# A change to a kernel

A Trainium2 kernel in Tile for eight cores. Each change is traced through the code before it is run; then its result is given, and at the end why.

## The inputs

From the reference program:

~~~python
D_MODEL = 1024
BATCH = 1
SEQ = 1024
DEPTH = 1
D_ATTN = D_MODEL // 2
HEAD_DIM_A = 64
N_HEADS_A = D_ATTN // HEAD_DIM_A
DILATED_BRANCHES = ((128, 1), (512, 4), (2048, 16))
BAND_BLOCK = 128
D_MLSTM = D_MODEL // 2
N_HEADS_M = 4
HEAD_DIM_M = D_MLSTM // N_HEADS_M
CONV_WIDTH = 4
MLSTM_CHUNK = 128
D_MIX = D_ATTN + D_MLSTM
PROJ_WIDTHS = (D_ATTN, D_ATTN, D_ATTN, D_MLSTM, D_MLSTM, D_MLSTM, N_HEADS_M, N_HEADS_M)
N_EXPERTS = 32
TOP_K = 4
D_EXPERT = D_MODEL
SWIGLU_LIMIT = 7.0
SWIGLU_ALPHA = 1.702
MOE_BLOCK = 128
DEEPNORM_ALPHA = (2 * DEPTH) ** 0.25
DEEPNORM_BETA = (8 * DEPTH) ** -0.25
LN_EPS = 1e-5
RMS_EPS = 1e-6
kernel_name = "hymba_dilated_mlstm_moe_deepnorm"
~~~

The reference program's inputs, by name, type and shape, before any split over the cores:

~~~text
x: bfloat16 [1, 1024, 1024]
w_in: bfloat16 [1, 1024, 3080]
conv_w: bfloat16 [1, 4, 512]
conv_b: bfloat16 [1, 512]
w_mq: bfloat16 [1, 4, 128, 128]
w_mk: bfloat16 [1, 4, 128, 128]
b_igate: bfloat16 [1, 4]
b_fgate: bfloat16 [1, 4]
mnorm_g: bfloat16 [1, 512]
w_out: bfloat16 [1, 1024, 1024]
ln1_g: bfloat16 [1, 1024]
ln1_b: bfloat16 [1, 1024]
w_router: bfloat16 [1, 1024, 32]
b_router: bfloat16 [1, 32]
w_gate: bfloat16 [1, 32, 1024, 1024]
b_gate: bfloat16 [1, 32, 1024]
w_up: bfloat16 [1, 32, 1024, 1024]
b_up: bfloat16 [1, 32, 1024]
w_down: bfloat16 [1, 32, 1024, 1024]
b_down: bfloat16 [1, 32, 1024]
ln2_g: bfloat16 [1, 1024]
ln2_b: bfloat16 [1, 1024]
~~~

## The kernel

This version passes the check below. Parts that the changes do not touch are left out, as marked.

~~~python
import numpy as np
import concourse.bass as bass
from concourse import mybir
from concourse.replica_groups import PhysicalAddress, get_dma_mask_from_physical, logical_to_physical_core_id
BF = mybir.dt.bfloat16
F32 = mybir.dt.float32
U32 = mybir.dt.uint32
I32 = mybir.dt.int32
CAP = 256
SYNC = mybir.DependencyInfo(mybir.DependencyClass.Sync, mybir.DependencyReason.SCHED_ONLY)
ALU = mybir.AluOpType
ACT = mybir.ActivationFunctionType
# ... lines 13 to 67 left out
def kernel(tc, ins, outs):
# ... lines 69 to 83 left out
    with tc.sbuf_pool(name="wpool", bufs=4) as wpool, tc.sbuf_pool(name="keep", bufs=1) as keep, tc.sbuf_pool(name="b16", bufs=2) as b16p:
# ... lines 85 to 94 left out
        idb = idt[:]
# ... lines 96 to 171 left out
        for o, nm, k in ((0, "b_gate", 32), (32, "b_up", 32), (64, "b_down", 32), (96, "mnorm_g", 4), (100, "ln1_g", 8), (108, "ln1_b", 8),
                         (116, "conv_w", 4), (120, "conv_b", 1)):
            src = ins[nm][0]
# ... lines 175 to 192 left out
        def xpose(t):
            p = ps(BF, [128, 8, 128])
            for d in range(8):
                nc.tensor.transpose(p[:, d, :], xs[:, t, 128 * d:128 * d + 128], idb)
# ... lines 197 to 210 left out
        nc.tensor.transpose(pcol[:], rows[:], idb)
# ... lines 212 to 230 left out
        def score(o, q, k, mask, first):
            nc.tensor.matmul(o, idb, mask, start=first, stop=False, skip_group_check=True)
# ... lines 233 to 266 left out
        mm_ = tc.manual_schedule(engines={mybir.EngineType.PE, mybir.EngineType.DVE, mybir.EngineType.Activation})
# ... lines 268 to 275 left out
        for w in range(4):
            nc.vector.tensor_scalar(dg[:, w, :], idb, cols[:, 116 + w:117 + w], None, ALU.mult)
# ... lines 278 to 280 left out
        for tl, nm in ((g1, "ln1_g"), (b1, "ln1_b")):
            nc.sync.dma_start(out=tl[:], in_=ins[nm][0].partition_broadcast(128))
        wts = {}
        def load_w(i, pool, parts=((0, 4), (4, 8))):
            e, nm = i // 3, ("w_gate", "w_up", "w_down")[i % 3]
            if (e, nm) not in wts:
                wts[e, nm] = pool.tile([128, 8, 1024], BF, name="wt", tag="b16" if pool is b16p else "wt")
            return [nc.sync.dma_start(out=wts[e, nm][:, a:b, :], in_=ins[nm][0, e, 128 * a:128 * b, :].rearrange("(k p) c -> p k c", p=128))
# ... lines 289 to 301 left out
        nc.vector.tensor_tensor(sel, idb[0:48, 0:16], idb[0:48, 16:32], ALU.add)
        nc.vector.tensor_tensor(sel, sel, idb[0:48, 32:48], ALU.add)
# ... lines 304 to 309 left out
        def gates_lf(pg):
            nc.vector.tensor_scalar(gi, pg[:, :, bass.ds(hd, 1)].squeeze(2), bigf[:, 0:1], None, ALU.add)
            nc.vector.tensor_scalar(gf, pg[:, :, bass.ds(hd + 4, 1)].squeeze(2), bigf[:, 1:2], None, ALU.add)
# ... lines 313 to 317 left out
            nc.vector.tensor_tensor_scan(lfp[:, 1:8], lf[:, 0:7], zer[:].to_broadcast([128, 7]), 0.0, ALU.add, ALU.add)
# ... lines 319 to 329 left out
        def gates_rows():
            p = ps()
            nc.tensor.matmul(p[0:48, 0:128], T3, idb, start=True, stop=True)
# ... lines 333 to 340 left out
        def conv(h):
# ... lines 342 to 349 left out
            nc.vector.scalar_tensor_tensor(xcT[:, hs], pc[:], cols[:, 120:121], sg[:], ALU.add, ALU.mult)
# ... lines 351 to 358 left out
        def vtok_a():
            p1 = ps(BF, [128, 8, 128])
            for t in range(8):
                nc.tensor.transpose(p1[:, t, :], vT[:, 128 * t:128 * t + 128], idb)
            nc.scalar.copy(va[:, 0, :, 0:64], p1[:, :, 0:64])
            return p1
        def vtok_b():
            p2 = ps(BF, [128, 2, 8, 64])
            for r in range(4):
                for b in range(2):
                    nc.tensor.transpose(p2[:, 0, 2 * r + b, :], vT[0:64, bass.ds(r + 512 * b, 128, step=4)], idb[0:64, 0:64])
            for b in range(8):
                nc.tensor.transpose(p2[:, 1, b, :], vT[0:64, bass.ds(b, 128, step=8)], idb[0:64, 0:64])
# ... lines 372 to 395 left out
        def bpost2(hh):
            for h in (hh,):
                Xh = s2p.tile([128, 4, 128], F32, name="X", tag="s2")
                Rh = s2p.tile([128, 4, 128], F32, name="R", tag="s2")
                for c in range(4):
                    nc.vector.scalar_tensor_tensor(Xh[:, c, :], mTf, bj[:, 4 * h + c:4 * h + c + 1], Bb[:, 4 * h + c, :], ALU.add, ALU.subtract)
# ... lines 402 to 418 left out
        def maxrow(h):
            p = ps()
            for b in range(4):
                nc.tensor.matmul(p[0:1, 128 * b:128 * b + 128], mtb[:, 4 * h + b:4 * h + b + 1], idb, start=b == 0, stop=b == 3, skip_group_check=True)
# ... lines 423 to 456 left out
        def S(g):
            cur, tot = groups[g]
            p = ps()
            for (kk, qq, mm, vt, outsl, n), off in cur:
                score(p[:, off:off + n], kk, qq, mm, off == 0)
# ... lines 462 to 464 left out
        def PV(g):
            cur, pt = groups[g]
            for (kk, qq, mm, vt, outsl, n), off in cur:
# ... lines 468 to 521 left out
        def state(h):
# ... lines 523 to 525 left out
            for c in range(4 * h, min(7, 4 * h + 4)):
                if c == 0:
                    nc.vector.tensor_copy(C[:, 1, :], p[:, 0, :])
                else:
                    nc.vector.scalar_tensor_tensor(C[:, c + 1, :], C[:, c, :], dcol[:, c:c + 1], p[:, c % 4, :], ALU.mult, ALU.add)
# ... lines 531 to 547 left out
        def router_pe():
# ... lines 549 to 552 left out
            nc.vector.tensor_tensor(cbr[:], pgb[:, 32:64], brt[:], ALU.add)
# ... lines 554 to 576 left out
        mm_ = tc.manual_schedule(engines={mybir.EngineType.PE, mybir.EngineType.DVE, mybir.EngineType.Activation, mybir.EngineType.Pool})
# ... lines 578 to 655 left out
        def busy(n, src):
            for i in range(n):
                nc.tensor.matmul(warm[:], idb, src, start=True, stop=True, skip_group_check=True)
        mm_ = tc.manual_schedule(engines={mybir.EngineType.PE})
# ... lines 660 to 671 left out
        mm_ = tc.manual_schedule(engines={mybir.EngineType.PE, mybir.EngineType.DVE, mybir.EngineType.Activation})
# ... lines 673 to 684 left out
        for dma in zeros + load_w(4, b16p, ((2, 5),)):
            tc.add_manual_dep(dma.ins, sqis[0].ins.name, SYNC, reason="the exchange of the features goes first")
# ... lines 687 to 705 left out
        def resid(h):
            hs = slice(512 * h, 512 * h + 512)
            nc.vector.scalar_tensor_tensor(z[:, hs], xo[:, hs], ALPHA, pys[h][:], ALU.mult, ALU.add)
        def ztr(h):
            pt_ = ps(F32, [128, 4, 128])
            for d in range(4):
                nc.tensor.transpose(pt_[:, d, :], z[:, 512 * h + 128 * d:512 * h + 128 * d + 128], idf)
            nc.scalar.copy(hT[:, 4 * h:4 * h + 4], pt_[:])
        pl = ps(F32, [128, 32])
        def router(h):
            for d in range(4 * h, 4 * h + 4):
                nc.tensor.matmul(pl[:], hT[:, d, :], gwr[:, d, :], start=d == 0, stop=d == 7)
        wout(0, 0)
        wout(1, 0)
        wout(0, 1)
        resid(0)
        nc.vector.bn_stats(st1[:, 0, :], z[:, 0:512])
        wout(1, 1)
        ztr(0)
        resid(1)
        nc.vector.bn_stats(st1[:, 1, :], z[:, 512:1024])
        ztr(1)
        router(0)
        router(1)
        mv1 = mx_.tile([128, 2], F32, name="mv1")
        nc.vector.bn_aggr(mv1[:], st1[:].rearrange("p a b -> p (a b)"))
        rstd1 = mx_.tile([128, 1], F32, name="rstd1")
        nc.scalar.activation(rstd1[:], mv1[:, 1:2], ACT.Ln, bias=epsl[:])
        nc.scalar.activation(rstd1[:], rstd1[:], ACT.Exp, scale=-0.5)
        nmu = mx_.tile([128, 1], F32, name="nmu")
        nc.vector.tensor_scalar(nmu[:], mv1[:, 0:1], -1.0, None, ALU.mult)
        zg1 = hres
        lg = mx_.tile([128, 32], F32, name="lg")
        v8 = mx_.tile([128, 8], F32, name="v8")
        H = [slice(512 * h, 512 * h + 512) for h in range(2)]
        nc.vector.scalar_tensor_tensor(zg1[:, H[0]], z[:, H[0]], mv1[:, 0:1], g1[:, H[0]], ALU.subtract, ALU.mult)
        nc.vector.scalar_tensor_tensor(hb[:, H[0]], zg1[:, H[0]], rstd1[:], b1[:, H[0]], ALU.mult, ALU.add)
        nc.vector.scalar_tensor_tensor(lg[:], cg[:], nmu[:], pl[:], ALU.mult, ALU.add)
        nc.vector.scalar_tensor_tensor(lg[:], lg[:], rstd1[:], cbr[:], ALU.mult, ALU.add)
        nc.vector.max(v8[:], lg[:])
        nm = mx_.tile([128, 1], F32, name="nm")
        nc.vector.tensor_scalar(nm[:], v8[:, 0:1], -1.0, None, ALU.mult)
        ex = mx_.tile([128, 32], F32, name="ex")
        last_exp = nc.scalar.activation(ex[:], lg[:], ACT.Exp, bias=nm[:])
        nc.scalar.preload_act_table_set("sigmoid_and_others")
        nc.vector.scalar_tensor_tensor(zg1[:, H[1]], z[:, H[1]], mv1[:, 0:1], g1[:, H[1]], ALU.subtract, ALU.mult)
        gsum = mx_.tile([128, 1], F32, name="gsum")
        nc.vector.scalar_tensor_tensor(gts[:], lg[:], v8[:, 3:4], ex[:], ALU.is_ge, ALU.mult, accum_out=gsum[:])
        nc.vector.reciprocal(gsum[:], gsum[:])
        last_g = nc.vector.tensor_scalar(gts[:], gts[:], gsum[:], None, ALU.mult)
        nc.vector.scalar_tensor_tensor(hb[:, H[1]], zg1[:, H[1]], rstd1[:], b1[:, H[1]], ALU.mult, ALU.add)
        nc.vector.scalar_tensor_tensor(hres[:], zg1[:], rstd1[:], b1[:], ALU.mult, ALU.add)
        mm_.__exit__(None, None, None)
        dump("gts", gts[:])
        dump("h", hres[:])
        nc.gpsimd.tensor_copy(V[:], vals)
        s2c.__exit__(None, None, None)
        ptp.__exit__(None, None, None)
        f4c.__exit__(None, None, None)
        b2c.__exit__(None, None, None)
        mix.__exit__(None, None, None)
        poc.__exit__(None, None, None)
        psc.__exit__(None, None, None)
        with tc.sbuf_pool(name="w2", bufs=1) as w2, tc.sbuf_pool(name="moe", bufs=1) as mo, tc.sbuf_pool(name="moe2", bufs=2) as mo2, \
                tc.sbuf_pool(name="sp", bufs=3) as sp, \
                tc.psum_pool(name="psg", bufs=2) as psg, tc.psum_pool(name="psd", bufs=4) as psd, tc.psum_pool(name="pst", bufs=2) as pst:
            NE = (mybir.EngineType.PE, mybir.EngineType.DVE, mybir.EngineType.Activation)
            bias3 = mo.tile([128, 96], F32, name="bias3")
            nc.scalar.copy(bias3[:], cols[:, 0:96])
            nc.scalar.activation(bias3[:, 32:64], cols[:, 32:64], ACT.Identity, bias=1.0)
            def wb(e):
                return lambda j, t: wts[e, ("w_gate", "w_up", "w_down")[j]][:, :, 128 * t:128 * t + 128], lambda j, t: bias3[:, 32 * j + 8 * e + t:32 * j + 8 * e + t + 1]
            gw = mo.tile([128, 8, CAP], BF, name="gw")
            uw = mo.tile([128, 8, CAP], BF, name="uw")
            sw = mo.tile([128, 8, CAP], BF, name="sw")
            yw = mo.tile([128, 8, CAP], BF, name="yw")
            for tl in (gw, uw):
                nc.scalar.mul(tl[:].rearrange("p a b -> p (a b)"), cb[:, 1024:3072], 0.0)
            xg = [mo.tile([128, 1024], BF, name=f"xg{k}") for k in range(8)]
            G4 = mo.tile([128, 8, 4], F32, name="G4")
            M4 = mo.tile([128, 8, 4], BF, name="M4")
            pos = mo.tile([128, 8, 4], F32, name="pos")
            gat = mo.tile([128, 8], F32, name="gat")
# ... lines 789 to 795 stand in the diff
                for i in range(n):
                    nc.tensor.matmul(warm2[:, 0:w], idb, cb[:, 0:w], start=True, stop=True, skip_group_check=True)
            def slots(S, pidx, e, h, k0):
                for r in range(8):
                    nc.tensor.matmul(pidx, S[:, r, 128 * h:128 * h + 128], V[:, r, e, :], start=(r == 0 and h == 0), stop=r == 7,
                                     skip_group_check=True)
                    if e < 2 and h == 0:
                        busy2(1, 192)
            def index(sx, ixo, n=2):
                nc.vector.tensor_tensor(ixo, sx[:, 0:n, 0], sx[:, 0:n, 1], ALU.add)
            def index2(sx, ixo, iso, gto, ac, n=2):
                nc.vector.tensor_tensor(gto, sx[:, 0:n, 2], sx[:, 0:n, 3], ALU.add)
                nc.vector.scalar_tensor_tensor(ac, sx[:, 0:n, 4], 1.0, slot_neg[:, 0:n], ALU.subtract, ALU.mult)
                nc.vector.tensor_tensor(iso, ac, ixo, ALU.add)
            with tc.collective(replica_groups=GROUPS, shared_outs=[gall[:], hall[0:1024, :]], sems=3) as cc:
                i0 = cc.remote_dma_broadcast_einops(hall[0:1024, 0:384], hb[:, 0:384], remote_sem=cc.sems[2], repeat="R p c -> S (R p) c")
                i1 = cc.remote_dma_broadcast_einops(gall[:], gts[:], remote_sem=cc.sems[0], repeat="R p c -> S p R c")
                i2 = cc.remote_dma_broadcast_einops(hall[0:1024, 384:1024], hb[:, 384:1024], remote_sem=cc.sems[1], repeat="R p c -> S (R p) c")
                cc.wait_inc(cc.sems[0], i1, acquire=[gall[:]])
                cc.wait_inc(cc.sems[2], i0, acquire=[hall[0:1024, 0:384]])
                cc.wait_inc(cc.sems[1], i2, acquire=[hall[0:1024, 384:1024]])
            man = tc.manual_schedule(engines=set(NE) | {mybir.EngineType.Pool})
            man.__enter__()
            m4 = nc.vector.tensor_scalar(M4[:], gall[:, :, bass.ds(pid * 4, 4)], 0.0, None, ALU.is_gt)
            nc.vector.tensor_copy(G4[:], gall[:, :, bass.ds(pid * 4, 4)])
            for dma in load_w(4, b16p, ((5, 8),)):
                tc.add_manual_dep(dma.ins, m4.ins.name, SYNC, reason="the exchange of h goes first")
            pp = pst.tile([128, 8, 4], F32, name="pp", tag="pst")
            nc.tensor.matmul(pp[:], tri_s, M4[:], start=True, stop=False, skip_group_check=True)
            for r in range(7):
                nc.tensor.matmul(pp[:, r + 1:8, :], ones_b, M4[:, r:r + 1, :].to_broadcast([128, 7 - r, 4]), start=False, stop=r == 6, skip_group_check=True)
            pcn = pst.tile([1, 4], F32, name="pcn", tag="pst")
            for r in range(8):
                nc.tensor.matmul(pcn[:], ones_b[:, 0:1], M4[:, r, :], start=r == 0, stop=r == 7)
            nc.vector.scalar_tensor_tensor(pos[:], pp[:], 1.0, M4[:], ALU.add, ALU.mult)
            nc.gpsimd.tensor_copy(V[:, :, :, 2], G4[:])
            nc.gpsimd.tensor_tensor(V[:, :, :, 3], G4[:], V[:, :, :, 2], ALU.subtract)
            def onehot(e, S, r0, r1, eng=nc.vector):
                for r in range(r0, r1):
                    eng.tensor_scalar(S[:, r, :], iota_c, pos[:, r, e:e + 1], None, ALU.is_equal)
            def find(e, S, sx):
                pidx = psd.tile([128, 2, 5], F32, name="pidx", tag="psd")
                for h in range(2):
                    slots(S, pidx[:, h, :], e, h, 0)
                return lambda: nc.vector.tensor_copy(sx[:], pidx[:])
            def locate(e, sx):
                sl = slice(2 * e, 2 * e + 2)
                index(sx, ix[:, sl])
                index2(sx, ix[:, sl], ixs[:, sl], gat[:, sl], acol[:, sl])
            def new_S():
                return sp.tile([128, 8, CAP], BF, name="S"), mo2.tile([128, 2, 5], F32, name="sx")
            def gather(k):
                return nc.gpsimd.indirect_dma_start(out=xg[k][:], out_offset=None, in_=hall[:, :],
# ... lines 849 to 867 stand in the diff
            def gu(W3, bias, t, xgT, W, rr, pre=(), post=()):
                p = psg.tile([128, 2, CAP], F32, name="pg", tag="psg")
                for j in range(2):
                    for d in range(8):
                        nc.tensor.matmul(dyn(p[:, j, 0:W], rr, "PE"), W3(j, t)[:, d], dyn(xgT[:, d, 0:W], rr, "PE"),
                                         start=(j == 0 and d == 0), stop=d == 7, skip_group_check=True)
                g, u, s = gw[:, t, 0:W], uw[:, t, 0:W], sw[:, t, 0:W]
                for f in pre:
                    f()
                nc.vector.tensor_scalar(dyn(g, rr, "DVE"), dyn(p[:, 0, 0:W], rr, "DVE"), bias(0, t), 7.0, ALU.add, ALU.min)
                nc.scalar.activation(dyn(u, rr, "ACT"), dyn(p[:, 1, 0:W], rr, "ACT"), ACT.Identity, bias=bias(1, t))
                nc.scalar.activation(dyn(s, rr, "ACT"), dyn(g, rr, "ACT"), ACT.Sigmoid, scale=1.702)
                for f in post:
                    f()
            def pair(t0, t1, W):
                g, u, s = gw[:, t0:t1, 0:W], uw[:, t0:t1, 0:W], sw[:, t0:t1, 0:W]
                return (lambda: nc.vector.tensor_scalar(u, u, -6.0, 8.0, ALU.max, ALU.min),
                        lambda: nc.vector.tensor_tensor(u, u, g, ALU.mult),
                        lambda: nc.vector.tensor_tensor(s, s, u, ALU.mult))
            def gate_up(W3, bias, xgT, W, rr, mid=lambda t: None, last=lambda: None):
                p01, p23, p45, p6, p7 = (pair(a, b, W) for a, b in ((0, 2), (2, 4), (4, 6), (6, 7), (7, 8)))
                pre = {2: p01[:1], 4: p23[:1], 6: p45[:1], 7: p6[:1]}
                post = {2: p01[1:2], 3: p01[2:], 4: p23[1:2], 5: p23[2:], 6: p45[1:2], 7: (p45[2], p6[1])}
                for t in range(8):
                    gu(W3, bias, t, xgT, W, rr, pre.get(t, ()), post.get(t, ()))
                    mid(t)
                last()
                for f in (p7[0], p6[2], p7[1], p7[2]):
                    f()
            def dn(W3, bias, dts, W, rr):
                pd = {}
                def mm(dt, ts):
                    if dt not in pd:
                        pd[dt] = psd.tile([128, 512], F32, name="pd", tag="psd")
                    for t in ts:
                        nc.tensor.matmul(dyn(pd[dt][:, 0:W], rr, "PE"), W3(2, dt)[:, t], dyn(sw[:, t, 0:W], rr, "PE"),
                                         start=t == 0, stop=t == 7)
                def out_(dt):
                    nc.scalar.activation(dyn(yw[:, dt, 0:W], rr, "ACT"), dyn(pd[dt][:, 0:W], rr, "ACT"), ACT.Identity, bias=bias(2, dt))
                for dt in dts[:3]:
                    mm(dt, range(7))
                for dt in dts[:3]:
                    mm(dt, [7])
                    out_(dt)
                for dt in dts[3:]:
                    mm(dt, range(8))
                    out_(dt)
            def fin(e, c, blocks):
                prev = dve = mul = None
                for h, gcol, icol, ye in blocks:
                    p = pst.tile([128, 4, 128], BF, name="pf", tag="pst")
                    for d in range(4):
                        nc.tensor.transpose(p[:, d, :], yw[:, 4 * c + d, 128 * h:128 * h + 128], idb)
                    o = ye[:, 512 * c:512 * c + 512]
                    if h == 0:
                        dve = nc.vector.tensor_scalar(o, p[:].rearrange("p a b -> p (a b)"), gcol, None, ALU.mult)
                    else:
                        mul = nc.scalar.mul(o, p[:].rearrange("p a b -> p (a b)"), gcol)
                    sc = nc.gpsimd.indirect_dma_start(out=ypart[c][:, :], out_offset=bass.IndirectOffsetOnAxis(ap=icol, axis=0),
                                                      in_=o, in_offset=None, compute_op=ALU.add)
                    if prev is not None:
                        tc.declare_no_dep(sc.ins, prev.ins, reason="the two blocks of an expert hold different rows")
                    prev = sc
                return dve, mul
            def blocks(e):
                return [(h, gat[:, 2 * e + h:2 * e + h + 1], ixs[:, 2 * e + h:2 * e + h + 1], xg[2 * e + h]) for h in range(2)]
            S0 = sp.tile([128, 8, CAP], BF, name="S")
            sx0 = mo.tile([128, 2, 5], F32, name="sx0")
            onehot(0, S0, 7, 8, nc.gpsimd)
            onehot(0, S0, 0, 7)
# ... lines 938 to 943 stand in the diff
            locate(0, sx0)
            for k in range(2):
                gather(k)
            S1, sx1 = new_S()
            onehot(1, S1, 0, 8)
            find(1, S1, sx1)()
            locate(1, sx1)
            for k in range(2, 4):
                last_gather = gather(k)
            for dma in load_w(5, b16p):
                tc.add_manual_dep(dma.ins, last_gather.ins.name, SYNC, reason="the gathers go first")
            ixf = mo.tile([128, 1], U32, name="ixf")
            ixsf = mo.tile([128, 1], U32, name="ixsf")
            gatf = mo.tile([128, 1], F32, name="gatf")
            acf = mo.tile([128, 1], F32, name="acf")
            nmax = nc.values_load(cnt[:, 4:5], min_val=0, max_val=1024, skip_runtime_bounds_check_because="a count of the 1024 tokens")
            with tc.If(nmax > CAP):
                with tc.For_i(0, 24, 1) as k:
                    left = nc.values_load(rem[:].rearrange("o a b -> o (a b)")[:, bass.ds(k, 1)], min_val=-1024, max_val=1024,
                                          skip_runtime_bounds_check_because="a count of the 1024 tokens less a multiple of 128 up to 896")
                    with tc.If(left > 0):
                        e = k // 6
                        xf = xg[7]
                        for kk in range(4, 7):
                            nc.gpsimd.memset(xg[kk][:, 0:1], 0.0)
                        bd_ = mo2.tile([128, 3, 8], F32, name="bd_")
                        for j in range(3):
                            nc.vector.tensor_copy(bd_[:, j, :], bias3[:, bass.ds(e * 8 + 32 * j, 8)])
                        pd_ = mo2.tile([128, 8], F32, name="pd_")
                        nc.vector.tensor_scalar(pd_[:], pos[:, :, bass.ds(e, 1)].squeeze(2), blk128[:, bass.ds(k % 6 + 2, 1)], None, ALU.subtract)
                        Vd = mo2.tile([128, 8, 5], BF, name="Vd")
                        nc.vector.tensor_copy(Vd[:], V[:, :, bass.ds(e, 1), :].squeeze(2))
                        S = sp.tile([128, 8, CAP], BF, name="S")
                        for r in range(8):
                            nc.vector.tensor_scalar(S[:, r, 0:128], iota_c[:, 0:128], pd_[:, r:r + 1], None, ALU.is_equal)
                        pidx = psd.tile([128, 1, 5], F32, name="pidx", tag="psd")
                        for r in range(8):
                            nc.tensor.matmul(pidx[:, 0, :], S[:, r, 0:128], Vd[:, r, :], start=r == 0, stop=r == 7)
                        sx = mo2.tile([128, 2, 5], F32, name="sx")
                        nc.vector.tensor_copy(sx[:, 0:1], pidx[:])
                        index(sx, ixf[:], 1)
                        index2(sx, ixf[:], ixsf[:], gatf[:], acf[:], 1)
                        nc.gpsimd.indirect_dma_start(out=xf[:], out_offset=None, in_=hall[:, :],
                                                     in_offset=bass.IndirectOffsetOnAxis(ap=ixf[:], axis=0))
                        xt, fx = tr([xf])
                        fx()
                        def wcols(nm, t):
                            return ins[nm][0, bass.ds(e, 1), :, bass.ds(128 * t, 128)].rearrange("o (k p) c -> p (o k) c", p=128)
                        n = 128
                        with tc.For_i(0, 8, 1) as t:
                            w = w2.tile([128, 2, 8, 128], BF, name="wf", tag="wt")
                            p = psg.tile([128, 2, CAP], F32, name="pg", tag="psg")
                            for j, nm in enumerate(("w_gate", "w_up")):
                                nc.sync.dma_start(out=w[:, j], in_=wcols(nm, t), allow_slow_non_contiguous=True)
                                for d in range(8):
                                    nc.tensor.matmul(p[:, j, 0:n], w[:, j, d, :], xt[:, d, 0:n], start=(j == 0 and d == 0), stop=d == 7, skip_group_check=True)
                            g, u, sg = gw[:, 0, 0:n], uw[:, 0, 0:n], gw[:, 1, 0:n]
                            nc.vector.tensor_scalar(g, p[:, 0, 0:n], bd_[:, 0, bass.ds(t, 1)], 7.0, ALU.add, ALU.min)
                            nc.scalar.activation(u, p[:, 1, 0:n], ACT.Identity, bias=bd_[:, 1, bass.ds(t, 1)])
                            nc.scalar.activation(sg, g, ACT.Sigmoid, scale=1.702)
                            nc.vector.tensor_scalar(u, u, -6.0, 8.0, ALU.max, ALU.min)
                            nc.vector.tensor_tensor(u, u, g, ALU.mult)
                            nc.vector.tensor_tensor(sw[:, bass.ds(t, 1), 0:n].squeeze(1), sg, u, ALU.mult)
                        with tc.For_i(0, 8, 1) as t:
                            w = w2.tile([128, 8, 128], BF, name="wf", tag="wt")
                            p = psd.tile([128, 512], F32, name="pd", tag="psd")
                            nc.sync.dma_start(out=w[:], in_=wcols("w_down", t), allow_slow_non_contiguous=True)
                            for d in range(8):
                                nc.tensor.matmul(p[:, 0:n], w[:, d, :], sw[:, d, 0:n], start=d == 0, stop=d == 7)
                            nc.scalar.activation(yw[:, bass.ds(t, 1), 0:n].squeeze(1), p[:, 0:n], ACT.Identity, bias=bd_[:, 2, bass.ds(t, 1)])
                        for c in range(2):
                            fin(0, c, [(0, gatf[:], ixsf[:], xf)])
            def early():
                for dma in load_w(6, w2):
                    tc.add_manual_dep(dma.ins, last_gather.ins.name, SYNC, reason="the gathers go first")
                for tl in (sw, yw):
                    nc.gpsimd.memset(tl[:], 0.0)
                busy2(3, 512)
            def fetch(e, sx):
                locate(e, sx)
                for k in range(2 * e, 2 * e + 2):
                    gather(k)
            engs = {"PE": nc.tensor, "DVE": nc.vector, "ACT": nc.scalar}
            regs = []
            def extent(e):
                n = nc.values_load(cnt[:, e:e + 1], engines=NE, min_val=1, max_val=CAP,
                                   skip_runtime_bounds_check_because="the count is clamped to 1..CAP when it is written")
                rr = {}
# ... lines 1032 to 1037 stand in the diff
            xt, fx = tr(xg[0:2])
            busy2(4, 512)
            fx()
            S2, sx2 = new_S()
            onehot(2, S2, 0, 8)
            S3, sx3 = new_S()
            for e in range(4):
                nxt = []
                def mid(t):
                    if e and t in (1, 2):
                        fin(e - 1, t - 1, blocks(e - 1))
                    if e == 0 and t == 0:
                        find(2, S2, sx2)()
                        fetch(2, sx2)
                        onehot(3, S3, 0, 8)
                    if e == 0 and t == 2:
                        find(3, S3, sx3)()
                        fetch(3, sx3)
                    if t == 4 and e < 3:
# ... lines 1057 to 1063 stand in the diff
                if e < 3:
                    fx()
                    dn(*wb(e), range(8), CAP, regs[e])
                for i in ((7, 8, 9), (10, 11), (), ())[e]:
                    load_w(i, b16p if i == 11 else wpool)
                if e == 1:
                    for tl, nm in ((g2, "ln2_g"), (b2, "ln2_b")):
                        dma = nc.sync.dma_start(out=tl[:], in_=ins[nm][0].partition_broadcast(128))
                        tc.add_manual_dep(dma.ins, last_gather.ins.name, SYNC, reason="the gathers go first")
            man.__exit__(None, None, None)
            rsum_ = b16p.tile([128, 2, 8, 512], BF, name="rsum", tag="b16")
            oall_ = w2.tile([128, 8, 1024], BF, name="oall", tag="wt")
            rsum = [rsum_[:, c] for c in range(2)]
            zh, zl = xg[0], xg[1]
            with tc.collective(replica_groups=GROUPS, shared_outs=[rsum[0][:], rsum[1][:]], shared_ins=[ypart[0][:, :], ypart[1][:, :]], sems=2) as cc:
                incs = []
                for c in range(2):
                    dn(*wb(3), range(4 * c, 4 * c + 4), CAP, regs[3])
                    last_dve, last_mul = fin(3, c, blocks(3))
                    if c:
                        with tc.issue_after(last_mul.ins):
                            nc.scalar.preload_act_table_set("natural_log_exp_and_others")
                    incs.append(cc.remote_dma_broadcast_einops(rsum[c][:], ypart[c][0:1024, :], remote_sem=cc.sems[c],
                                                               rearrange="R (S p) c -> S p R c"))
                for c in range(2):
                    cc.wait_inc(cc.sems[c], incs[c], acquire=[rsum[c][:]], acquire_for_writing=[ypart[c][:, :]])
            with tc.issue_after(last_dve.ins):
                nc.vector.tensor_scalar(zh[:], hres[:], ALPHA, None, ALU.mult)
                dzl = nc.vector.scalar_tensor_tensor(zl[:], hres[:], ALPHA, zh[:], ALU.mult, ALU.subtract)
            with tc.issue_after(dzl.ins):
                nc.vector.memset(oall_[:], 0.0)
            st = mo.tile([128, 3, 6], F32, name="st")
            spans = [(0, 0, 512), (1, 0, 256), (1, 256, 512)]
            pzs = []
            for c, a, b in spans:
                p = psd.tile([128, 512], F32, name="pz", tag="psd")
                for i, r in enumerate((zh, zl)):
                    nc.tensor.matmul(p[:, 0:b - a], idb, r[:, 512 * c + a:512 * c + b], start=i == 0, stop=False, skip_group_check=True)
                pzs.append(p[:, 0:b - a])
            warm = psg.tile([128, 512], F32, name="warm", tag="psg")
            for r in range(3):
                nc.tensor.matmul(warm[:], idb, zl[:, 0:512], start=True, stop=True, skip_group_check=True)
            for k, (c, a, b) in enumerate(spans):
                for r in range(8):
                    nc.tensor.matmul(pzs[k], idb, rsum[c][:, r, a:b], start=False, stop=r == 7, skip_group_check=True)
                if c == 0:
                    warm = psg.tile([128, 512], F32, name="warm", tag="psg")
                    for r in range(5):
                        nc.tensor.matmul(warm[:], idb, rsum[0][:, r, :], start=True, stop=True, skip_group_check=True)
                nc.vector.bn_stats(st[:, k, :], pzs[k])
            mv = mo.tile([128, 2], F32, name="mv")
            nc.vector.bn_aggr(mv[:], st[:].rearrange("p a b -> p (a b)"))
            nmu = mo.tile([128, 1], F32, name="nmu")
            nc.vector.tensor_scalar(nmu[:], mv[:, 0:1], -1.0, None, ALU.mult)
            rstd = mo.tile([128, 1], F32, name="rstd")
            nmr = mo.tile([128, 1], F32, name="nmr")
            ob = mo.tile([128, 1024], BF, name="ob")
            with tc.manual_schedule(engines={mybir.EngineType.DVE, mybir.EngineType.Activation}):
                nc.scalar.activation(rstd[:], mv[:, 1:2], ACT.Ln, bias=epsl[:])
                nc.scalar.activation(rstd[:], rstd[:], ACT.Exp, scale=-0.5)
                nc.scalar.mul(nmr[:], nmu[:], rstd[:])
                for o in (slice(0, 256), slice(256, 512)):
                    nc.scalar.activation(ob[:, o], pzs[0][:, o], ACT.Identity, bias=nmr[:], scale=rstd[:])
                zc = hres[:, 512:1024]
                for k in (1, 2):
                    o = slice(256 * k - 256, 256 * k)
                    nc.vector.scalar_tensor_tensor(zc[:, o], pzs[k], mv[:, 0:1], g2[:, 256 * k + 256:256 * k + 512], ALU.subtract, ALU.mult)
                nc.vector.scalar_tensor_tensor(ob[:, 512:1024], zc, rstd[:], b2[:, 512:1024], ALU.mult, ALU.add)
                for o in (slice(0, 256), slice(256, 512)):
                    nc.vector.tensor_tensor(ob[:, o], ob[:, o], g2[:, o], ALU.mult)
                    nc.vector.tensor_tensor(ob[:, o], ob[:, o], b2[:, o], ALU.add)
            for cs in (slice(512, 1024), slice(0, 512)):
                nc.sync.dma_start(out=out[0, 0:128, cs], in_=ob[:, cs])
            cuts = [slice(512, 1024), slice(0, 256), slice(256, 512)]
            with tc.collective(replica_groups=GROUPS, shared_outs=[oall_[:]], sems=6) as cc:
                for arm in tc.SwitchCoreId([mybir.EngineType.Pool], n=128):
                    rank, pa, mask = _to_rank0(arm)
                    if rank == 0:
                        cc.wait_entry_barrier(synchronizes=[oall_[:]])
                    for c, cs in enumerate(cuts if rank else ()):
# ... lines 1144 to 1154 left out
~~~

## The check

Each version is built for the chip and then run in the instruction-level simulator with its race detector on. The run must end, and the outputs must be finite and agree with the reference within bounds. A version can fail by a data race, a semaphore race, a deadlock, NaN or inf, wrong values, a read of memory that it has not written, or a refusal by the build. The simulator fills memory that was never written with NaN and refuses most reads of bytes that still belong to an earlier tile. Tile gives a tile its slot at its first write; tiles of one tag take their slots in the order in which the code first writes them, while other ready work may be reordered; a deadlock over slots is found when the kernel is built. The race detector takes semaphore waits and drains, with what follows from them, as order. Queue order serves between TensorE's matmuls and transposes, except in the row-tile case below; on another engine it does not order a compute instruction's write after an earlier compute instruction's read, whatever the distance. It also counts as data races, when nothing orders them, two engines on one PSUM bank and 32-partition quadrant, reads included; two matmuls from different row tiles of one tiling mode into one bank and quadrant; and two Pool instructions in which different Q7 cores both read or both write the same 16 partitions, the cores being counted from each operand's start partition. A wait on an engine's compute instruction covers its earlier compute instructions. Most reads of SBUF or PSUM bytes last written under another tensor's name are refused, padding included.

## Change 1, to the kernel above

~~~diff
--- before.py
+++ after.py
@@ -789,7 +789,7 @@
             ix = mo.tile([128, 8], U32, name="ix")
             ixs = mo.tile([128, 8], U32, name="ixs")
             acol = mo.tile([128, 8], F32, name="acol")
-            cnt = mo.tile([1, 8], I32, name="cnt")
+            cnt = mo.tile([1, 12], I32, name="cnt")
             rem = mo.tile([1, 4, 6], I32, name="rem")
             warm2 = psg.tile([128, 512], F32, name="warm2", tag="psg")
             def busy2(n, w):
@@ -849,19 +849,24 @@
                                                     in_offset=bass.IndirectOffsetOnAxis(ap=ix[:, k:k + 1], axis=0))
             def dyn(ap, rr, eng):
                 return ap.shape_from_register(rr[eng]) if rr else ap
-            def tr(xs_, both=True):
+            def tr(xs_, both=True, rr=None):
                 xgT = mo2.tile([128, 8, CAP], BF, name="xgT")
                 evict = []
                 for h, xh in enumerate(xs_):
                     p = pst.tile([128, 8, 128], BF, name="pt", tag="pst")
                     for d in range(8):
-                        nc.tensor.transpose(p[:, d, :], xh[:, 128 * d:128 * d + 128], idb)
+                        if h and rr:
+                            nc.tensor.matmul(p[:, d, :].shape_from_register(rr["mm"]), xh[:, 128 * d:128 * d + 128], idb.shape_from_register(rr["mm"]), is_transpose=True)
+                        else:
+                            nc.tensor.transpose(p[:, d, :], xh[:, 128 * d:128 * d + 128], idb)
                     evict.append((xgT[:, :, 128 * h:128 * h + 128], p))
                 def finish():
                     for o, p in evict:
                         if both:
                             nc.vector.tensor_copy(o[:, 0:4], p[:, 0:4])
                             nc.scalar.copy(o[:, 4:8], p[:, 4:8])
+                        elif rr and p is evict[1][1]:
+                            nc.vector.tensor_copy(o.shape_from_register(rr["to"]), p[:].shape_from_register(rr["from"]))
                         else:
                             nc.vector.tensor_copy(o, p[:])
                 return xgT, finish
@@ -938,6 +943,7 @@
             take0 = find(0, S0, sx0)
             nc.vector.tensor_scalar(cnt[:, 0:4], pcn[:], 1.0, float(CAP), ALU.max, ALU.min)
             nc.vector.reduce_max(cnt[:, 4:5], pcn[:], axis=AX.X)
+            nc.vector.tensor_scalar(cnt[:, 8:12], cnt[:, 0:4], -128.0, 1.0, ALU.add, ALU.max)
             nc.vector.tensor_tensor(rem[:], pcn[:].unsqueeze(2).to_broadcast([1, 4, 6]), blk128[0:1, 2:8].unsqueeze(1).to_broadcast([1, 4, 6]), ALU.subtract)
             busy2(3, 512)
             take0()
@@ -1032,6 +1038,12 @@
                 for nm, en in engs.items():
                     rr[nm] = en.shape_register(e)
                     en.move_shape([rr[nm]], [[(1, n)]])
+                if e:
+                    m = nc.values_load(cnt[:, 8 + e:9 + e], engines=NE[:2], min_val=1, max_val=CAP - 128,
+                                       skip_runtime_bounds_check_because="the count is clamped to 1..CAP - 128 when it is written")
+                    for nm, en, i, pat in (("mm", nc.tensor, 4, []), ("from", nc.vector, 4, [(128, 8)]), ("to", nc.vector, 5, [(CAP, 8)])):
+                        rr[nm] = en.shape_register(i)
+                        en.move_shape([rr[nm]], [pat + [(1, m)]])
                 regs.append(rr)
             early()
             extent(0)
@@ -1057,7 +1069,7 @@
                         extent(e + 1)
                 def last():
                     if e < 3:
-                        nxt.extend(tr(xg[2 * e + 2:2 * e + 4], both=False))
+                        nxt.extend(tr(xg[2 * e + 2:2 * e + 4], both=False, rr=regs[e + 1]))
                 gate_up(*wb(e), xt, CAP, regs[e], mid, last)
                 if nxt:
                     xt, fx = nxt
~~~

### Trace

1. The hunks, in order.
 - `cnt` grows from `[1, 8]` to `[1, 12]` I32 in pool `mo`, 16 bytes more.
 - `tr` gets `rr=None`. For the second block (`h` = 1) with `rr` set, each of the eight transposes into `p` (tag `pst`) becomes `nc.tensor.matmul(..., is_transpose=True)`, with output and moving operand shaped by `rr["mm"]`. In `finish`, the second block's copy takes its shapes from `rr["to"]` and `rr["from"]`.
 - One DVE instruction writes `cnt[:, 8:12]`.
 - `extent(e)`, for `e` above 0, loads `m` on PE and DVE and sets shape register 4 on PE and 4 and 5 on DVE.
 - `last` passes `rr=regs[e + 1]` to `tr`.
 No semaphore, pool tag or PSUM tile is added.

2. The count. `cnt[:, 0:4]` is `max(pcn, 1)` then `min(.., 256)`. The new line is `tensor_scalar(cnt[:, 8:12], cnt[:, 0:4], -128.0, 1.0, ALU.add, ALU.max)`. For n = 1, 128, 129, 200, 256 it gives m = 1, 1, 1, 72, 128. The Trainium skill gives VectorE fp32 arithmetic with integers exact below 2^24, so these are exact. The load bounds are 1 and `CAP - 128` = 128, and m stays inside them. `cnt[:, 8 + e:9 + e]` for e = 1, 2, 3 reads elements 9, 10, 11, all below 12 and all written. `reduce_max` writes element 4 only. The new instruction reads what the DVE instruction two places earlier wrote; a same-engine read after write needs a wait, and Tile derives it from the tile accesses of `cnt`. The PE and DVE loads depend on the same tile in the same way.

3. Are the keys present when `tr` asks for them? At e = 0, `mid(4)` calls `extent(1)`, which appends `regs[1]` with `mm`, `from` and `to`. Then `last` calls `tr(xg[2:4], both=False, rr=regs[1])`. At e = 1 it uses `regs[2]`, at e = 2 `regs[3]`. At e = 3 the guard `if e < 3` skips it. `regs[0]` lacks the new keys but never reaches `tr`: the first call is `tr(xg[0:2])`. The overflow path calls `tr([xf])` with `both=True`, so `finish` takes its first branch and never evaluates `evict[1]`.

4. What does the short transpose compute? `transpose(out, in_, identity)` is `in_.T @ identity`, so `xh[:, 128*d : 128*d+128]` is stationary: 128 tokens on the partitions, 128 columns. The moving operand is `idb`, cut to its first m columns. The output has 128 feature partitions and m token columns, `p[:, d, 0:m]`. Cutting the identity cuts tokens, which is the wanted axis; cutting the stationary side would have cut features. Operand order agrees: `xh` second, `idb` third. Output and input are both BF, as a transpose requires. Both shaped operands have one free dimension with step 1, matching `[] + [(1, m)]`.

5. Does an odd m harm a neighbour? The Trainium skill says a 2-byte transpose writes aligned pairs and zeroes the half-word after an odd count. Each row `p[:, d]` starts at 256·d bytes, a multiple of 4. With m = 1 the zero lands in column 1; with m = 127 in column 127; m = 128 is even. The extra write stays inside row d of the same tile, so row d+1 is untouched. The copy below never reads that column.

6. Start flags. The new call names neither `start` nor `stop`, whose defaults are not printed. A 2-byte transpose overwrites whatever its flag and clears the bank's bits. Eight transposes share the 2 KiB bank of `p` (8·128·2 = 2048 bytes), but none accumulates, so clearing the bits loses no data.

7. The copy. The source is `p[:]`, bf16 in PSUM with rows 128 apart: `from` is `[(128, 8), (1, m)]`. The destination is `xgT[:, :, 128:256]`, rows 256 apart: `to` is `[(CAP, 8), (1, m)]`. The base offset of 128 stays with `o`. For m = 72 and row 3, source elements 384..455 go to `xgT` elements 896..967, which is `xgT[:, 3, 128:200]`. The source bytes are exactly those written in step 4, so nothing unwritten is read. DVE may read bf16 from PSUM, and the output is SBUF, so the rule about narrow PSUM writes does not apply.

8. Who reads the columns now left unwritten, `xgT[:, d, 128+m:256]`? Only `gu` reads `xgT`, as `dyn(xgT[:, d, 0:W], rr, "PE")` with count n. For n = 200, m = 72 and columns 0..199 are all written. For n = 129, m = 1 covers column 128. For n = 256, m = 128 covers all. For n at most 128 the reads end within block 0, which is still copied whole. Expert 0 runs with `regs[0]` and a fully written `xgT`. The gate-up passes over the full width in `pair` read `gw`, `uw` and `sw`, and `fin` reads `yw`; their tails come from the zero fills or an earlier expert, as before, and not from `xgT`. No NaN or stale read arises.

9. Reuse of registers 4 and 5. Registers 0 to 3 are one per expert, while 4 and 5 are rewritten by `extent(2)` and `extent(3)`. Can a rewrite overtake a user? The users for expert 1 are the PE transposes in `last` and the DVE copy in `fx()`, both in iteration 0. `extent(2)` comes at t = 4 of iteration 1, after `dn` of expert 0 (64 matmuls) and five `gu` calls (80 matmuls) on PE. On DVE, five bias instructions, five `pair` instructions through t = 4 and two `fin` multiplies lie between, 12 against a queue of 8. PE and DVE are both in `man`, so program order holds. Even a queue that read shapes late would have passed the users. The case of `extent(3)` is the same. Experts' `n` registers are separate and untouched.

10. Engine and legality points. `NE[:2]` is PE and DVE, the two engines whose registers take `m`. PE already takes one shape register for both output and moving operand in `gu`; here the same pair is used with `mm`. A two-dimension shape on DVE and register indices 4 and 5 are new forms; the Trainium skill does not give the number of shape registers, and no printed line refuses them.

11. Ordering. `p` and `xgT` keep their names, pools and first-write order. The second block's transposes still follow its gather through `xg`, and the copy still follows through `p`. Each `p` is a bank of its own, so the DVE copy meets no other live tile there. No wait is removed.

12. Weighing. The riskiest access is the PE read of `xgT` past column 128. It closes on `cnt[:, 8:12]` being `max(n - 128, 1)`, which makes n equal 128 + m whenever n exceeds 128. What remains open is only the acceptance of a two-dimension shape, of indices 4 and 5, and of the bare `is_transpose` call. The forecast is that the version passes.

Verdict before the run: it passes the check (chance of passing: 80 in 100).

### Result

The version passed the check.

## Why change 1 passed

A near version read memory that it had not written, or went out of bounds:

~~~text
concourse.bass_interp.WorkerFailure: Worker process crashed during simulation: 1 (exit code 1), 3 (exit code 1), 4 (exit code 1), 5 (exit code 1), 6 (exit code 1), 7 (exit code 1), 8 (exit code 1)
Worker 1 raised RuntimeError: Attempt to read data for psum tensor pt_1513 (id: 85) accessed memory that's potentially conflicting with
- po1_394 (line 426, id: 17)
- pcn_1199 (line 827, id: 75)
(The other workers' errors are in this exception's `raised`, and on stderr.)
~~~

From that version to this one (the hunks that bear on the fault; one other is left out):

~~~diff
--- before.py
+++ after.py
@@ -857,5 +857,5 @@
                     for d in range(8):
                         if h and rr:
-                            nc.tensor.matmul(p[:, d, :].shape_from_register(rr), xh[:, 128 * d:128 * d + 128], idb.shape_from_register(rr), is_transpose=True)
+                            nc.tensor.matmul(p[:, d, :].shape_from_register(rr["mm"]), xh[:, 128 * d:128 * d + 128], idb.shape_from_register(rr["mm"]), is_transpose=True)
                         else:
                             nc.tensor.transpose(p[:, d, :], xh[:, 128 * d:128 * d + 128], idb)
@@ -866,4 +866,6 @@
                             nc.vector.tensor_copy(o[:, 0:4], p[:, 0:4])
                             nc.scalar.copy(o[:, 4:8], p[:, 4:8])
+                        elif rr and p is evict[1][1]:
+                            nc.vector.tensor_copy(o.shape_from_register(rr["to"]), p[:].shape_from_register(rr["from"]))
                         else:
                             nc.vector.tensor_copy(o, p[:])
@@ -1037,12 +1039,14 @@
                     rr[nm] = en.shape_register(e)
                     en.move_shape([rr[nm]], [[(1, n)]])
-                m = nc.values_load(cnt[:, 8 + e:9 + e], engines=(mybir.EngineType.PE,), min_val=1, max_val=CAP - 128,
-                                   skip_runtime_bounds_check_because="the count is clamped to 1..CAP - 128 when it is written")
-                rr["second"] = nc.tensor.shape_register(4 + e)
-                nc.tensor.move_shape([rr["second"]], [[(1, m)]])
+                if e:
+                    m = nc.values_load(cnt[:, 8 + e:9 + e], engines=NE[:2], min_val=1, max_val=CAP - 128,
+                                       skip_runtime_bounds_check_because="the count is clamped to 1..CAP - 128 when it is written")
+                    for nm, en, i, pat in (("mm", nc.tensor, 4, []), ("from", nc.vector, 4, [(128, 8)]), ("to", nc.vector, 5, [(CAP, 8)])):
+                        rr[nm] = en.shape_register(i)
+                        en.move_shape([rr[nm]], [pat + [(1, m)]])
                 regs.append(rr)
             early()
             extent(0)
-            xt, fx = tr(xg[0:2], rr=regs[0]["second"])
+            xt, fx = tr(xg[0:2])
             busy2(4, 512)
             fx()
~~~

The place that could break is `finish`. The second block's transposes now write only m columns of each 128-column row of `p`, so a copy of all of `p[:]` would read columns that this tile never wrote. The line that prevents it is `nc.vector.tensor_copy(o.shape_from_register(rr["to"]), p[:].shape_from_register(rr["from"]))`. Its patterns `[(128, 8), (1, m)]` and `[(CAP, 8), (1, m)]` cover just the written columns.

The near version shortened the transposes with `shape_from_register(rr)` but had no such branch, so `finish` read whole rows. Its run stopped on a read of `pt_1513` that conflicts with `pcn_1199` and `po1_394`, earlier PSUM tiles. `pcn` shares the tag `pst` with `pt`. The message does not name the reading call; likely it is the first, `tr(xg[0:2], rr=regs[0]["second"])`, whose default `both=True` reads `p[:, 0:4]` and `p[:, 4:8]`. This version makes that call without `rr`, so its transposes are whole.

Downstream, `gu` reads n columns of `xgT`. For n above 128, m is n - 128 and all are written; otherwise the reads end in block 0.

The deciding rule, that most reads of bytes still belonging to an earlier tile are refused, comes from the check and the message. On a chip the stale columns would lie beyond the n that `gu` reads; not run.

The trace in hindsight. The forecast was right. Steps 7 and 8 decided it: the copy's source is exactly what the transposes wrote, and `gu` reads no further than 128 + m. Recounted: for m = 72, row 3 goes from elements 384..455 to 896..967; step 9's 64 and 80 matmuls and its 12 DVE instructions also hold. Step 8 is false in one sentence: `gu` is not the only reader of an `xgT` tile, since the overflow path's matmuls read `xt[:, d, 0:n]`. That does no harm, because `tr([xf])` is called without `rr` and writes all 128 columns that they read.

The result settles the doubts of steps 10 and 12, that the build takes the two-dimension shape, registers 4 and 5, and the `is_transpose` call, and step 6's doubt about the group check. Step 6 named the unprinted defaults for `start` and `stop`, but did not rest on them: a 2-byte transpose overwrites whatever its flag.

To carry over. When a write into a reused PSUM tile is shortened to a runtime count, check that every copy out of that tile is shortened by the same count and row steps, at every call and in both branches of the copy, and that later readers stop within it.
